# A change to a kernel

A Trainium2 kernel in Tile. Each change is traced through the code before it is run; then its result is given, and at the end why.

## The inputs

From the reference program:

~~~python
D_MODEL = 2048
BATCH = 1
SEQ = 256
DEPTH = 2
N_EVEN = (DEPTH + 1) // 2
N_ODD = DEPTH // 2
DN_ALPHA = (2.0 * DEPTH) ** 0.25
DN_BETA = (8.0 * DEPTH) ** -0.25
LN_EPS = 1e-5
CS_BLOCK = 128
POOL_WIDTH = D_MODEL // 2
POOL_WINDOWS = (2, 4, 8, 16)
POOL_GROUPS = len(POOL_WINDOWS)
POOL_GROUP_DIM = POOL_WIDTH // POOL_GROUPS
SB_HEADS = 8
SB_HEAD_DIM = (D_MODEL - POOL_WIDTH) // SB_HEADS
SB_WIDTH = SB_HEADS * SB_HEAD_DIM
SB_BLOCK = 128
EVEN_IN = POOL_WIDTH + 3 * SB_WIDTH
EVEN_MIX = POOL_WIDTH + SB_WIDTH
SGU_WIDTH = D_MODEL
SGU_GROUPS = 8
SGU_GROUP_DIM = SGU_WIDTH // SGU_GROUPS
SGU_CHUNK = 128
ODD_IN = 2 * SGU_WIDTH
FFN_DIM = 5632
N_EXPERTS = 8
TOP_K = 2
EXPERT_DIM = 1408
kernel_name = 'hybrid_pool_stickbreak_sgu_moe_deepnorm'
_first_inputs = setup_inputs
_narrow_inputs = setup_inputs
~~~

The reference program's inputs, by name, type and shape:

~~~text
x: float32 [1, 256, 2048]
even_w_in: float32 [1, 2048, 4096]
even_pool_w: float32 [1, 4, 256, 256]
even_pool_scale: float32 [1, 1024]
even_w_out: float32 [1, 2048, 2048]
even_ln1_g: float32 [1, 2048]
even_ln1_b: float32 [1, 2048]
even_ffn_w_gu: float32 [1, 2048, 11264]
even_ffn_w_down: float32 [1, 5632, 2048]
even_ln2_g: float32 [1, 2048]
even_ln2_b: float32 [1, 2048]
odd_w_in: float32 [1, 2048, 4096]
odd_sgu_ln_g: float32 [1, 2048]
odd_sgu_ln_b: float32 [1, 2048]
odd_sgu_w: float32 [1, 8, 128, 128]
odd_sgu_b: float32 [1, 8, 128]
odd_w_out: float32 [1, 2048, 2048]
odd_ln1_g: float32 [1, 2048]
odd_ln1_b: float32 [1, 2048]
odd_router: float32 [1, 2048, 8]
odd_moe_w_gu: float32 [1, 8, 2048, 2816]
odd_moe_w_down: float32 [1, 8, 1408, 2048]
odd_ln2_g: float32 [1, 2048]
odd_ln2_b: float32 [1, 2048]
~~~

## The kernel

This version passes the check below. Parts that the changes do not touch are left out, as marked.

~~~python
import math
from contextlib import ExitStack
from functools import partial
import numpy as np
import concourse.bass as bass
import concourse.tile as tile
from concourse import mybir
F32 = mybir.dt.float32
F32R = mybir.dt.float32r
BF16 = mybir.dt.bfloat16
I32 = mybir.dt.int32
AF = mybir.ActivationFunctionType
ALU = mybir.AluOpType
AX = mybir.AxisListType
P = 128
D = 2048
KC = D // P
NT = 2
CB = 512
NCB = D // CB
WINDOWS = (2, 4, 8, 16)
NEXP = 8
FF_BLOCKS = 5632 // CB
EXP_W = (512, 512, 384)
EXP_KC = 1408 // P
ALPHA = 4.0 ** 0.25
EPS = 1e-5
PIECE = 4
HALF = 2
SLIM = 64
SLIMS = 4
REST = NEXP - 1
RSQRT_MAGIC = float(0x5F3759DF)
C_IDENT = 0
C_LT = 128
C_ONE = 256
C_IOTA1 = 384
C_IOTA8 = 512
C_LOWER = 520
C_PLACE = C_LOWER + REST * REST
C_IOTA7 = C_PLACE + REST * REST
C_MAIN = C_IOTA7 + REST + 1
C_NSUF = C_MAIN
C_NONE = C_NSUF + 128
C_NEG = C_NONE + 128
C_BAND = C_NEG + 128
C_ALL = C_BAND + 4 * 384
def make_consts():
    c = np.zeros((P, C_ALL), np.float32)
    i = np.arange(P)
    c[:, C_IDENT:C_IDENT + P] = np.eye(P)
    c[:, C_NSUF:C_NSUF + P] = np.where(i[:, None] >= i[None, :], -1.0, 0.0)
    c[:, C_NONE:C_NONE + P] = -1.0
    c[:, C_NEG:C_NEG + P] = np.where(i[:, None] >= i[None, :], -1e30, 0.0)
    c[:, C_LT:C_LT + P] = i[:, None] < i[None, :]
    c[:, C_ONE:C_ONE + P] = 1.0
    c[:, C_IOTA1:C_IOTA1 + P] = i[None, :] + 1
    c[:, C_IOTA8:C_IOTA8 + NEXP] = np.arange(NEXP)[None, :] - NEXP
    e = np.arange(REST)
    c[:, C_LOWER:C_LOWER + REST * REST] = (e[None, :] < e[:, None]).reshape(1, -1)
    c[:, C_PLACE:C_PLACE + REST * REST] = np.repeat(e, REST)[None, :]
    c[:, C_IOTA7:C_IOTA7 + REST] = e[None, :]
    pos = np.arange(2 * P)
    for g, w in enumerate(WINDOWS):
        cnt = np.minimum(pos + 1, w).astype(np.float32)
        s, t = pos[:, None], pos[None, :]
        m = np.where((s <= t) & (s > t - w), np.float32(1.0) / cnt[None, :], np.float32(0.0))
        m = (m - np.eye(2 * P, dtype=np.float32)).astype(np.float32)
        o = C_BAND + g * 384
        c[:, o:o + 256] = m[:P]
        c[:, o + 256:o + 384] = m[P:, P:]
    return c
class Trunk:
    def __init__(self, ctx, tc, i, out):
        self.ctx, self.tc, self.nc, self.i, self.out = ctx, tc, tc.nc, i, out
    def pool(self, name, bufs=1, side=None, space=None):
        kw = {} if space is None else {"space": space}
        return self.tc.tile_pool(name=name, bufs=bufs, side=side, **kw)
    def acc(self):
        return self.pacc.tile([P, CB], F32, tag="acc", name="acc")
    def ps(self):
        return self.pps.tile([P, CB], F32, tag="ps", name="ps")
    def unit(self, name, dt=F32R, shape=None):
        return self.punit.tile(shape or [P, 8, P], dt, tag="unit", name=name)
    def after(self, ins, fence):
        if fence is not None:
            self.tc.add_manual_dep(ins.ins, fence.ins.name, mybir.DependencyInfo(
                mybir.DependencyClass.NoSync, mybir.DependencyReason.DATA), reason="order")
    def load(self, src, w=CB):
        nc = self.nc
        fence = self.plan.pop(0) if self.plan else None
        src = src.rearrange("p (k n) -> p k n", n=w)
        kc = src.shape[1]
        raw = self.praw.tile([P, kc, w], F32, tag="raw", name="raw")
        wh = self.pw.tile([P, kc, w], F32R, tag="wh", name="wh")
        wl = self.pw.tile([P, kc, w], F32R, tag="wl", name="wl")
        self.issued = nc.sync.dma_start(raw, src)
        nc.scalar.copy(wh, raw)
        self.after(nc.vector.tensor_tensor(wl, raw, wh.bitcast(F32), ALU.subtract), fence)
        return wh, wl, kc
    def loads(self, src, w=CB):
        return [self.load(src[kg], w) for kg in range(src.shape[0])]
    def mm3(self, acc, xh, xl, wh, wl, first, last):
        mm = self.nc.tensor.matmul
        mm(acc, xh, wh, start=first, stop=False)
        mm(acc, xh, wl, start=False, stop=False)
        mm(acc, xl, wh, start=False, stop=last)
    def heads_first(self, groups, lhs, t):
        acc, mm = self.acc(), self.nc.tensor.matmul
        n = sum(g[2] for g in groups)
        k0, late = 0, []
        def remainders():
            for k, wl in late:
                mm(acc, lhs(k, t)[0], wl, start=False, stop=k == n - 1)
            late.clear()
        for wh, wl, kc in groups:
            now = []
            for j in range(kc):
# ... lines 119 to 126 left out
        return acc
    def blocks(self, groups, lhs, tiles, w=CB, between=None, at=8):
        accs = {t: self.acc() for t in tiles}
        n = sum(g[2] for g in groups)
        k0 = 0
        for wh, wl, kc in groups:
            for s in range(0, kc, HALF):
                for t in tiles:
                    for j in range(s, min(s + HALF, kc)):
                        k = k0 + j
                        xh, xl = lhs(k, t)
                        self.mm3(accs[t][:, :w], xh, xl, wh[:, j, :], wl[:, j, :], k == 0, k == n - 1)
                self.step_fill()
                if between is not None and k0 + s + HALF >= at:
                    between()
                    between = None
            k0 += kc
        return accs
    def step_fill(self):
        if self.fill:
            stage = self.fill.pop(0)
            if stage is not None:
                stage()
    def block(self, groups, lhs, t, w=CB, between=None, at=8):
        return self.blocks(groups, lhs, [t], w, between, at)[t]
    def split_evac(self, src, hi, lo):
        self.nc.scalar.copy(hi, src)
        return self.nc.vector.tensor_tensor(lo, src, hi.bitcast(F32), ALU.subtract)
    def transpose4(self, src, n=4):
        ps = self.ps()
        for j in range(n):
            self.nc.tensor.transpose(ps[:, j * P:(j + 1) * P], src[:, j * P:(j + 1) * P], self.ident)
        return ps
    def load_gb(self, g, b):
        res = []
        for v in (g, b):
            cols = []
            for half in range(2):
                r = self.unit("gb", F32, [P, 1024])
                self.nc.sync.dma_start(r, v[half * 1024:(half + 1) * 1024].partition_broadcast(P))
                cols += [r[:, :CB], r[:, CB:]]
            res.append(cols)
        return res
    def stats_tile(self):
        return self.psm.tile([P, NCB, 6], F32, tag="stats", name="stats", bufs=4)
    def rstd(self, stats):
        nc, s = self.nc, self.psm
        mv = s.tile([P, 2], F32, tag="mv", name="mv", bufs=4)
        y = s.tile([P, 1], F32, tag="lny", name="lny", bufs=4)
        nc.vector.bn_aggr(mv, stats)
        v = s.tile([P, 1], F32, tag="lnv", name="lnv", bufs=4)
        w = s.tile([P, 1], F32, tag="lnw", name="lnw", bufs=4)
        q = s.tile([P, 1], F32, tag="lnq", name="lnq", bufs=4)
# ... lines 180 to 186 left out
    def nmr(self, mean, rstd):
        r = self.psm.tile([P, 1], F32, tag="nmr", name="nmr", bufs=4)
        self.nc.vector.scalar_tensor_tensor(r, mean, -1.0, rstd, ALU.mult, ALU.mult)
        return r
    def ln_apply(self, x, mean, rstd, G, B, out=None):
        v = self.nc.vector
        out = x if out is None else out
        v.scalar_tensor_tensor(out, x, mean, G, ALU.subtract, ALU.mult)
        v.scalar_tensor_tensor(out, out, rstd, B, ALU.mult, ALU.add)
    def add_stats(self, t, n, acc, stats, first):
        nc = self.nc
        hs = self.h[t][:, n * CB:(n + 1) * CB]
        if first:
            nc.vector.scalar_tensor_tensor(hs, hs, ALPHA, acc, ALU.mult, ALU.add)
        else:
            nc.vector.tensor_tensor(hs, hs, acc, ALU.add)
        if stats is not None:
            nc.vector.bn_stats(stats[:, n, :], hs)
    def ln_to_lhs(self, t, stats, which, xT):
# ... lines 206 to 210 left out
        for half in range(2):
            xh = self.unit("xh")
            xl = self.unit("xl")
            for q in range(2):
# ... lines 215 to 221 left out
                f = self.pln.tile([P, 4, P], F32, tag="lnT", name="lnT")
# ... lines 223 to 228 left out
    def finish_h(self, G, B):
        v = self.nc.vector
        def piece(t, n, fence):
            hs = self.h[t][:, n * CB:(n + 1) * CB]
            self.after(v.tensor_tensor(hs, hs, G[n], ALU.mult), fence)
            v.tensor_tensor(hs, hs, B[n], ALU.add)
        self.todo = [(t, n, piece) for n in range(NCB) for t in range(NT)]
    def flush(self, fence, k=2):
        for _ in range(min(k, len(self.todo))):
            t, n, piece = self.todo.pop(0)
            piece(t, n, fence)
    @staticmethod
    def lhs_of(xT):
        def lhs(k, t):
            xh, xl = xT[t, k // 8]
            return xh[:, k % 8, :], xl[:, k % 8, :]
        return lhs
    def even_mixer(self):
        nc, i = self.nc, self.i
        xT = {}
        first = []
        def load_x(half, parts):
            raws = {}
# ... lines 252 to 263 left out
        for half in range(2):
            xs = load_x(half, 4 if half == 0 else 2)
            next(xs)
            for k in range(8 * half, 8 * half + 8, 2):
                if half == 0 or k % 4 == 0:
                    next(xs, None)
                o = k % PIECE * CB
                if k == 0:
                    first += [self.load(w0[0, :, j * CB:(j + 1) * CB]) for j in range(2)]
                elif half == 0:
                    first.append(self.load(w0[k // PIECE, :, o:o + 2 * CB]))
                elif o == 0:
                    first.append(self.load(w0[k // PIECE]))
            next(xs, None)
        self.load_consts()
        lhs = self.lhs_of(xT)
        with self.pool("att", side="right") as pa:
            self.pa = pa
            self.ca = pa.tile([P, C_ALL - C_MAIN], F32, tag="ca", name="ca", bufs=1)
# ... lines 283 to 285 left out
            self.poolw = pa.tile([P, 4, 2, 256], F32, tag="poolw", name="poolw", bufs=1)
            self.pscale = pa.tile([P, 8], F32, tag="pscale", name="pscale", bufs=1)
            self.negm = pa.tile([P, P], BF16, tag="negm", name="negm", bufs=1)
            self.identb = pa.tile([P, P], BF16, tag="identb", name="identb", bufs=1)
# ... lines 290 to 293 left out
            for n in range(8):
                groups = first if n == 0 else self.loads(i["even_w_in"][n])
                if n == 2:
                    nc.sync.dma_start(self.ca, i["consts"][:, C_MAIN:C_ALL])
# ... lines 298 to 306 left out
                if n >= 6:
                    p = {}
                both = self.blocks(groups, lhs, range(NT)) if n == 0 else None
                for t in range(NT):
                    acc = both[t] if n == 0 else self.block(groups, lhs, t)
                    if n < 2:
                        nc.scalar.copy(v[t][:, n * CB:(n + 1) * CB], acc)
                    elif n < 6:
                        tok = pa.tile([P, CB], F32, tag="tok", name="tok", bufs=2)
# ... lines 316 to 318 left out
                    else:
                        p[t] = pa.tile([P, CB], F32, tag="p", name="p", bufs=3)
# ... lines 321 to 327 left out
        def mlhs(k, t):
            m = mixA if k < 8 else mixP
            return m[t][0][:, k % 8, :], m[t][1][:, k % 8, :]
        return mlhs
    def attention(self, half, qT, kT, v):
        nc, pa = self.nc, self.pa
        if self.mixA is None:
            self.mixA = {t: (self.unit("mAh"), self.unit("mAl")) for t in range(NT)}
        W = 3 * P
        mm = nc.tensor.matmul
        Zs, As = {}, {}
        def scores(hl):
            Z = Zs[hl] = self.ps()
            mm(Z[:, 0:256], kT[:, hl, 0:P], qT[:, hl, :], start=True, stop=False, skip_group_check=True)
            mm(Z[:, 256:W], kT[:, hl, P:], qT[:, hl, P:], start=False, stop=False, skip_group_check=True)
            mm(Z[:, 0:P], self.identb, self.negm, start=False, stop=False, skip_group_check=True)
            mm(Z[:, 256:W], self.identb, self.negm, start=False, stop=False, skip_group_check=True)
            L = As[hl] = pa.tile([P, W], F32, tag="attL", name="attL", bufs=2)
            nc.scalar.activation(L, Z[:, :W], AF.Abs)
            nc.scalar.activation(L, L, AF.Exp, scale=-1.0)
            nc.scalar.activation(L, L, AF.Ln, bias=1.0)
            nc.vector.scalar_tensor_tensor(L, Z[:, :W], 0.0, L, ALU.max, ALU.add)
        def weights(hl):
            Z, L = Zs[hl], As[hl]
            mm(Z[:, :W], self.nsuf, L, start=False, stop=False, skip_group_check=True)
            mm(Z[:, P:256], self.none, L[:, 256:W], start=False, stop=True, skip_group_check=True)
            a = As[hl] = pa.tile([P, W], F32, tag="atta", name="atta", bufs=2)
            nc.scalar.activation(a, Z[:, :W], AF.Exp)
        def values(hl):
            a = As[hl]
            O = self.ps()
            head = half * 4 + hl
            hs = slice(head * P, (head + 1) * P)
            mm(O[:, 0:256], v[0][:, hs], a[:, 0:256], start=True, stop=False, skip_group_check=True)
            mm(O[:, P:256], v[1][:, hs], a[:, 256:W], start=False, stop=True, skip_group_check=True)
            for t in range(NT):
                hi, lo = self.mixA[t]
                self.split_evac(O[:, t * P:(t + 1) * P], hi[:, head, :], lo[:, head, :])
        S = [None if c == "-" else partial({"s": scores, "w": weights, "v": values}[c[0]], int(c[1])) for c in
             "s0 s1 - w0 w1 v0 s2 v1 s3 - w2 w3 v2 v3".split()]
        return S
    def pool_mixer(self, n, t, p):
        nc, pa = self.nc, self.pa
        mm = nc.tensor.matmul
        if self.mixP is None:
            self.mixP = {}
        dTs = {}
        def means(gl):
# ... lines 376 to 387 left out
            dTs[gl] = pa.tile([P, 2, P], F32, tag="dT", name="dT", bufs=2)
            nc.scalar.copy(dTs[gl], ps[:, 0:256].rearrange("p (c t) -> p c t", c=2))
        def project(gl):
            if t not in self.mixP:
                self.mixP[t] = (self.unit("mPh"), self.unit("mPl"))
            hi, lo = self.mixP[t]
            g = n * 2 + gl
            y = self.ps()
            for d in range(2):
                for c in range(2):
                    mm(y[:, d * P:(d + 1) * P], self.poolw[:, g, c, d * P:(d + 1) * P], dTs[gl][:, c, :],
                       start=d == 0 and c == 0, stop=c == 1, skip_group_check=True)
            for d in range(2):
                ch = g * 2 + d
# ... lines 402 to 407 left out
    def out_proj(self, w, lhs, g, b, router=None, norm=None):
        stats = [self.stats_tile() for _ in range(NT)]
        for n in range(NCB):
            groups = self.loads(w[n])
            if n == NCB - 1:
                G, B = self.load_gb(g, b)
            for t in range(NT):
                step = None
                if router is not None and n:
                    step = lambda: router(t, n - 1)
                elif norm is not None and t and n == NCB - 1:
                    step = lambda: norm(0, stats[0])
                acc = self.block(groups, lhs, t, between=step)
                self.add_stats(t, n, acc, stats[t], True)
                if router is not None and n == NCB - 1:
                    router(t, n)
        if norm is not None:
            norm(1, stats[1])
        return stats, G, B
    def ffn(self, xT, G, B, norm):
        nc, i = self.nc, self.i
        lhs = self.lhs_of(xT)
        stats = [self.stats_tile() for _ in range(NT)]
        with self.pool("ffn", side="right") as pf:
            def gate_up(j):
                accs = {}
                hT = {}
                for u in range(2):
                    groups = self.loads(i["even_ffn_gu"][j, u])
                    for t in range(NT):
                        accs[u, t] = (self.heads_first if j == u == t == 0 else self.block)(groups, lhs, t)
                        if j == 1 or (j == 0 and u == 1):
                            self.flush(self.lo_ins)
                        if u == 1:
                            hT[t] = self.swiglu(pf, accs[0, t], accs[1, t], CB, 4, "f")
                return hT
            def down(j, hT, last):
                groups = [self.loads(i["even_ffn_down"][j, n]) for n in range(NCB)]
                order = [(t, n) for t in range(NT) for n in range(NCB)] if last else \
                        [(t, n) for n in range(NCB) for t in range(NT)]
                G = B = None
                if last:
                    G, B = self.load_gb(i["even_ln2_g"], i["even_ln2_b"])
                for t, n in order:
                    acc = self.block(groups[n], lambda k, t: (hT[t][0][:, k, :], hT[t][1][:, k, :]), t)
                    self.add_stats(t, n, acc, stats[t] if last else None, j == 0)
                    if last and (t, n) in ((1, 0), (1, NCB - 1)):
                        norm(int(n == NCB - 1), stats[int(n == NCB - 1)])
                return G, B
# ... lines 457 to 459 left out
            for j in range(FF_BLOCKS):
                hT = gate_up(j)
                if prev is not None:
                    down(j - 1, prev, False)
                prev = hT
            G, B = down(FF_BLOCKS - 1, prev, True)
        return G, B
    def swiglu(self, pf, gate, up, w, nch, tag):
        nc = self.nc
        s = self.pln.tile([P, CB], F32, tag="lnT", name="silu")
        nc.scalar.activation(s[:, :w], gate[:, :w], AF.Silu)
        nc.vector.tensor_tensor(s[:, :w], s[:, :w], up[:, :w], ALU.mult)
        ps = self.transpose4(s, nch)
        hi = pf.tile([P, 4, P], F32R, tag="hTh", name="hTh", bufs=4 if tag == "f" else 3)
        lo = pf.tile([P, 4, P], F32R, tag="hTl", name="hTl", bufs=4 if tag == "f" else 3)
        pv = ps[:, :w].rearrange("p (c t) -> p c t", c=nch)
        self.lo_ins = self.split_evac(pv, hi[:, :nch, :], lo[:, :nch, :])
        return hi, lo
    def sgu(self, xT, G0, B0):
# ... lines 479 to 481 left out
        with self.pool("sgu", side="right") as pg:
            wT = pg.tile([P, 8, P], F32, tag="sguw", name="sguw", bufs=1)
            bB = self.unit("sgub", F32)
            v = {(t, hf): pg.tile([P, 1024], F32, tag="sguv", name="sguv", bufs=4)
# ... lines 486 to 489 left out
            G = B = None
            for n in range(8):
                groups = self.loads(i["odd_w_in"][n])
                if n == 1:
                    nc.sync.dma_start(wT, i["odd_sgu_w"].rearrange("p (g t) -> p g t", g=8))
# ... lines 495 to 497 left out
                if n == 3:
                    G, B = self.load_gb(i["odd_sgu_ln_g"], i["odd_sgu_ln_b"])
                for t in range(NT):
                    acc = (self.heads_first if n == t == 0 else self.block)(groups, lhs, t)
                    if n < 4:
                        vs = v[t, n // 2][:, (n % 2) * CB:(n % 2 + 1) * CB]
# ... lines 504 to 526 left out
                    else:
                        q = n - 4
                        u = pg.tile([P, CB], F32, tag="sguu", name="sguu", bufs=1)
                        nc.scalar.activation(u, acc, AF.Gelu_apprx_tanh)
                        ps = self.transpose4(u).rearrange("p (c t) -> p c t", c=4)
                        m = self.pln.tile([P, 4, P], F32, tag="lnT", name="sgum")
# ... lines 533 to 539 left out
    def router_prep(self, pm):
        nc, i = self.nc, self.i
        self.gR = pm.tile([P, 2, P], F32, tag="Dt", name="gR", bufs=2)[:, 0, :].rearrange("p (k e) -> p k e", k=KC)
        tmp = self.pln.tile([P, KC * (NEXP + 2)], F32, tag="lnT", name="bR")
        bR = tmp[:, :KC * NEXP].rearrange("p (k e) -> p k e", k=KC)
        cols = tmp[:, KC * NEXP:].rearrange("p (a c) -> p a c", a=2)
        red = pm.tile([P, 2 * NEXP], F32, tag="rred", name="rred", bufs=1)
        self.rows = pm.tile([P, 2 * NEXP], F32, tag="rrows", name="rrows", bufs=1)
# ... lines 548 to 557 left out
    def router_step(self, t, n):
        nc = self.nc
        ps = self.transpose4(self.h[t][:, n * CB:(n + 1) * CB])
        rT = self.pln.tile([P, CB], F32, tag="lnT", name="rT")
        nc.scalar.copy(rT, ps)
        for j in range(4):
            k = n * 4 + j
            nc.tensor.matmul(self.lg[t][:, :NEXP], rT[:, j * P:(j + 1) * P], self.gR[:, k, :],
                             start=k == 0, stop=k == KC - 1)
    def token_parts(self, src, dst, q, fence):
        cs = slice(q * CB, (q + 1) * CB)
        self.nc.scalar.copy(dst[0][:, cs], src)
        self.after(self.nc.vector.tensor_tensor(dst[1][:, cs], src, dst[0][:, cs].bitcast(F32), ALU.subtract), fence)
    def moe(self, pm, stats, G, B):
        nc, tc, i = self.nc, self.tc, self.i
        xtok = {}
        sel, pos1, gg = {}, {}, {}
        gall = pm.tile([P, 3, P], F32R, tag="gg", name="gg", bufs=1)
        self.fold = pm.tile([P, P], F32R, tag="fold", name="fold", bufs=1)
# ... lines 577 to 581 left out
        for t in range(NT):
            gg[t] = gall[:, 0:t + 2:t + 1, :]
        for t in range(NT):
            for half in range(2):
                xtok[t, half] = (self.unit("xth", shape=[P, 1024]), self.unit("xtl", shape=[P, 1024]))
        gates = {}
        for t in range(NT):
# ... lines 589 to 596 left out
            lrow = pm.tile([P, NEXP], F32, tag="lrow", name="lrow", bufs=1)
            logits = pm.tile([P, NEXP], F32, tag="logits", name="logits", bufs=1)
# ... lines 599 to 607 left out
        self.plan += [fence] * 3
        self.keep_busy(8, self.c[:, :CB // 2].bitcast(BF16))
        self.after(nc.vector.tensor_tensor(hs[0], hs[0], G[0], ALU.mult), fence)
        self.after(nc.vector.tensor_tensor(hs[0], hs[0], B[0], ALU.add), fence)
        for t in range(NT):
            pp = self.ps()
            if t == 1:
                mm(pp[:, :NEXP], self.c[:, C_ONE:C_ONE + P], sel[0], start=True, stop=False)
            mm(pp[:, :NEXP], self.c[:, C_LT:C_LT + P], sel[t], start=t == 0, stop=True)
            pos1[t] = pm.tile([P, NEXP], F32, tag="pos1", name="pos1", bufs=2)
            ins = nc.vector.scalar_tensor_tensor(pos1[t], pp[:, :NEXP], 1.0, sel[t], ALU.add, ALU.mult)
            self.after(ins, fence)
        self.keep_busy(6, self.c[:, :CB // 2].bitcast(BF16))
        gat = self.gather(xtok, [pos1[t][:, 0:1] for t in range(NT)], gg, 0, 0, num=1)
        fence = self.last
        for n in range(NCB):
            if n:
                self.after(nc.vector.tensor_tensor(hs[n], hs[n], G[n], ALU.mult), fence)
                self.after(nc.vector.tensor_tensor(hs[n], hs[n], B[n], ALU.add), fence)
            self.token_parts(h0[n], xtok[0, n // 2], n % 2, fence)
            self.token_parts(hs[n], xtok[1, n // 2], n % 2, fence)
        def gate_cols(t, gates, at, num):
            gv = gg[t][:, 1, at:at + 2 * num].rearrange("p (e s) -> p e s", s=2)
            nc.scalar.copy(gv[:, :, 0], gates)
            nc.vector.tensor_tensor(gv[:, :, 1], gates, gv[:, :, 0].bitcast(F32), ALU.subtract)
        for t in range(NT):
            gate_cols(t, gates[t], 0, NEXP)
        cnt = self.ps()
        mm(cnt[:, :NEXP], self.c[:, C_ONE:C_ONE + P], sel[0], start=True, stop=False)
        mm(cnt[:, :NEXP], self.c[:, C_ONE:C_ONE + P], sel[1], start=False, stop=True)
        most = pm.tile([P, 1], I32, tag="most", name="most", bufs=1)
        nc.vector.tensor_reduce(most, cnt[:, :NEXP], AX.X, ALU.max)
        fstats = [self.stats_tile() for _ in range(NT)]
        for q in range(4):
            gat[3](q)
        gat[4]()
        many = pm.tile([P, REST], F32, tag="many", name="many", bufs=1)
        nc.vector.tensor_scalar(many, cnt[:, 1:NEXP], float(SLIM), None, ALU.is_gt)
        def gather(k, num):
            return self.gather(xtok, [posP[t][:, k:k + num] for t in range(NT)], gg, NEXP + k, 0, num=num)
        ids, posP, full = [], [], pm.tile([P, 1], I32, tag="full", name="full", bufs=1)
        def prepare():
            order = self.order(many, pos1, gates, gate_cols, posP, full)
            ins, v = nc.values_load_multi_w_load_instructions(
                order[0:1, :], engines=[mybir.EngineType.SP], min_val=1, max_val=REST)
            self.after(ins[0], self.issued)
            ids.extend(v)
        for n, (p, ahead) in enumerate([(0, (0, 2)), (0, None), (1, (2, 1)), (0, None)]):
            cur = gat
            e = ids[n - 1] if n else 0
            hT = self.expert_up(e, cur, p, None if n else prepare)
            step = None
            if ahead is not None:
                gat = gather(*ahead)
                gat[4]()
                step = gat[3]
            self.expert_down(e, cur, p, hT, n == 0, None, step)
        full_v = nc.values_load(full[0:1, 0:1], min_val=0, max_val=REST)
        with tc.If(full_v < REST - SLIMS + 1) as slim:
            A, d4 = self.gather_slim(xtok, [posP[t][:, REST - SLIMS:] for t in range(NT)])
            for p in range(SLIMS):
                self.slim_expert(ids[REST - SLIMS + p], p, A, d4, gg, NEXP + REST - SLIMS + p,
                                 fstats if p == SLIMS - 1 else None)
        with slim.Else():
            for k in range(REST - SLIMS, REST, 2):
                gat = gather(k, 2)
                gat[4]()
                for q in range(4):
                    gat[3](q)
                for p in range(2):
                    hT = self.expert_up(ids[k + p], gat, p)
                    self.expert_down(ids[k + p], gat, p, hT, False, fstats if k + p == REST - 1 else None)
        G, B = self.load_gb(i["odd_ln2_g"], i["odd_ln2_b"])
        self.final_norm(fstats, G, B)
        most_v = nc.values_load(most[0:1, 0:1], min_val=0, max_val=2 * P)
        with tc.If(most_v > P):
            pr = pm.tile([P, NT, NEXP], F32, tag="pr", name="pr", bufs=1)
            for t in range(NT):
                nc.vector.tensor_copy(pr[:, t, :], pos1[t])
            with tc.For_i(0, NEXP) as e:
                gat = self.gather(xtok, [pr[:, t, 0:1] for t in range(NT)], gg, 0, P, num=1)
                gat[4]()
                for q in range(4):
                    gat[3](q)
                hT = self.expert_up(e, gat, 0)
                self.expert_down(e, gat, 0, hT, False, None)
                sh = self.pln.tile([P, NT, 3 * NEXP], F32, tag="lnT", name="sh")
                for t in range(NT):
                    gv = gg[t][:, 1, :2 * NEXP]
                    nc.vector.tensor_copy(sh[:, t, :NEXP], pr[:, t, :])
                    nc.vector.tensor_copy(sh[:, t, NEXP:], gv.bitcast(F32))
                    nc.vector.tensor_copy(pr[:, t, 0:NEXP - 1], sh[:, t, 1:NEXP])
                    nc.vector.tensor_copy(gv[:, 0:2 * NEXP - 2], sh[:, t, NEXP + 2:3 * NEXP])
            for t in range(NT):
                for n in range(NCB):
                    nc.vector.bn_stats(fstats[t][:, n, :], self.h[t][:, n * CB:(n + 1) * CB])
            self.final_norm(fstats, G, B)
    def final_norm(self, stats, G, B):
        nc = self.nc
        for t in range(NT):
            mean, rstd = self.rstd(stats[t])
            nmr = self.nmr(mean, rstd)
            for n in range(NCB):
                hs = self.h[t][:, n * CB:(n + 1) * CB]
                if n == 0:
                    o2 = self.pw.tile([P, NCB, CB], F32, tag="wh", name="o")
                o = o2[:, n, :]
                if n == 0:
                    self.ln_apply(hs, mean, rstd, G[n], B[n], o)
                else:
                    nc.scalar.activation(o, hs, AF.Identity, bias=nmr, scale=rstd)
                    nc.vector.tensor_tensor(o, o, G[n], ALU.mult)
                    nc.vector.tensor_tensor(o, o, B[n], ALU.add)
                nc.sync.dma_start(self.out[t * P:(t + 1) * P, n * CB:(n + 1) * CB], o)
    def top2(self, logits):
        nc, s = self.nc, self.pm
        vec = nc.vector
        def small(tag, w=NEXP, bufs=2):
            return s.tile([P, w], F32, tag=tag, name=tag, bufs=bufs)
        m8 = small("m8", bufs=1)
        vec.max(m8, logits)
        i8 = self.c[:, C_IOTA8:C_IOTA8 + NEXP]
        eq, idx, ohs = [], [], []
        for r in range(2):
            eq.append(small(f"eq{r}", bufs=1))
            idx.append(small(f"idx{r}", 1, bufs=1))
            ohs.append(small(f"oh{r}", bufs=1))
            vec.scalar_tensor_tensor(eq[r], logits, m8[:, r:r + 1], i8, ALU.is_equal, ALU.mult)
            if r:
# ... lines 737 to 754 left out
    def gather(self, xtok, pos, gg, e, offset, num=2):
        nc, pm = self.nc, self.pm
        mm = nc.tensor.matmul
        Dt = []
        for t in range(NT):
            d = pm.tile([P, 2, P], F32R, tag="Dt", name="Dt", bufs=2)[:, :num, :]
            for p in range(num):
                if offset:
                    nc.vector.tensor_scalar(d[:, p, :], self.iota1, float(offset), pos[t][:, p:p + 1],
                                            ALU.add, ALU.is_equal)
                else:
                    self.last = nc.vector.tensor_scalar(d[:, p, :], self.iota1, pos[t][:, p:p + 1], None,
                                                        ALU.is_equal)
            Dt.append(d)
        xe = {}
        us = {}
        def quarter(q):
            for part in range(2):
                if q % (3 - num) == 0:
                    us[part] = self.unit("xe", shape=[P, (3 - num) * 4, num * P])
                u = us[part][:, q % (3 - num) * 4:q % (3 - num) * 4 + 4, :]
                for r in range(2):
                    ps = self.ps()
                    for j in range(2):
                        o = ps[:, j * num * P:(j + 1) * num * P]
                        c = q * 4 + r * 2 + j
                        cs = slice((c % 8) * P, (c % 8 + 1) * P)
                        for t in range(NT):
                            mm(o, xtok[t, c // 8][part][:, cs], Dt[t].rearrange("p a b -> p (a b)"),
                               start=j == 0 and t == 0, stop=t == 1, skip_group_check=True)
                    nc.scalar.copy(u[:, r * 2:r * 2 + 2, :],
                                   ps[:, :2 * num * P].rearrange("p (c t) -> p c t", c=2))
                xe[q, part] = u
        DTs, gss = [], []
        def slots():
            for p in range(num):
                DT, gs = self.slots([Dt[t][:, p, :] for t in range(NT)], gg, e + p)
                DTs.append(DT)
                gss.append(gs)
        return xe, DTs, gss, quarter, slots
    def slots(self, d, gg, col):
        nc, pm = self.nc, self.pm
        ps = self.ps()
        for t in range(NT):
            nc.tensor.matmul(ps[:, t * 256:(t + 1) * 256], d[t], gg[t], start=t == 0, stop=True,
                             skip_group_check=True)
        DT = pm.tile([P, NT, P], F32R, tag="DT", name="DT", bufs=3)
        pv = ps.rearrange("p (a b) -> p a b", a=2)
        nc.scalar.copy(DT, pv[:, :, 0:P])
        gs = pm.tile([P, 1], F32, tag="gs", name="gs", bufs=4)
        nc.vector.tensor_reduce(gs, pv[:, :, P + 2 * col:P + 2 * col + 2], AX.XY, ALU.add)
        return DT, gs
    def order(self, hv, pos1, gates, gate_cols, posP, full):
        nc, pm = self.nc, self.pm
        v = nc.vector
        R = REST
        def tile(tag, shape, dt=F32, bufs=1):
            return pm.tile(shape, dt, tag=tag, name=tag, bufs=bufs)
        def rows(x):
            return x.unsqueeze(1).to_broadcast([P, R, R])
        def square(c):
            return self.c[:, c:c + R * R].rearrange("p (a b) -> p a b", a=R)
        e7 = self.c[:, C_IOTA7:C_IOTA7 + R]
        rank, a, b = (tile(f"ord{k}", [P, R]) for k in range(3))
        H = tile("ordH", [P, 1])
        ids = tile("ids", [P, R], I32)
        sq, perm = tile("ordsq", [P, R, R]), tile("perm", [P, R, R])
        self.after(v.tensor_reduce(H, hv, AX.X, ALU.add), self.lo_ins)
        v.tensor_copy(full, H)
        v.tensor_tensor(sq, rows(hv), square(C_LOWER), ALU.mult)
        v.tensor_reduce(rank, sq, AX.X, ALU.add)
        v.scalar_tensor_tensor(a, e7, H, rank, ALU.add, ALU.subtract)
        v.tensor_tensor(b, rank, a, ALU.subtract)
        v.tensor_tensor(b, b, hv, ALU.mult)
        v.tensor_tensor(a, a, b, ALU.add)
        v.tensor_tensor(perm, rows(a), square(C_PLACE), ALU.is_equal)
        v.tensor_scalar(b, e7, 1.0, None, ALU.add)
        v.tensor_tensor(sq, perm, rows(b), ALU.mult)
        v.tensor_reduce(b, sq, AX.X, ALU.add)
        v.tensor_copy(ids, b)
        for t in range(NT):
            g = tile("gateP", [P, R], bufs=2)
            x = tile("posP", [P, R], bufs=2)
            for dst, src in ((x, pos1[t]), (g, gates[t])):
                v.tensor_tensor(sq, perm, rows(src[:, 1:NEXP]), ALU.mult)
                v.tensor_reduce(dst, sq, AX.X, ALU.add)
            gate_cols(t, g, 2 * NEXP, R)
            posP.append(x)
        return ids
    def gather_slim(self, xtok, pos):
        nc, pm = self.nc, self.pm
        mm = nc.tensor.matmul
        slots = self.iota1[:, :SLIM].unsqueeze(1).to_broadcast([P, 2, SLIM])
        d4 = []
        for t in range(NT):
            d = pm.tile([P, SLIMS, 2, SLIM], F32R, tag="Dt", name="d4", bufs=2)
            for p in range(SLIMS):
                nc.vector.tensor_scalar(d[:, p], slots, pos[t][:, p:p + 1], None, ALU.is_equal)
            d4.append(d)
        A = []
        w = SLIMS * SLIM
        for c in range(KC):
            if c % 2 == 0:
                u = self.unit("xs", shape=[P, 2, SLIMS, 2, SLIM])
            ps = self.ps()
            cs = slice((c % 8) * P, (c % 8 + 1) * P)
            for part in range(2):
                for t in range(NT):
                    mm(ps[:, part * w:(part + 1) * w], xtok[t, c // 8][part][:, cs], d4[t][:, :, 0, :],
                       start=part == 0 and t == 0, stop=t == 1, skip_group_check=True)
            nc.scalar.copy(u[:, c % 2], ps.rearrange("p (a e s) -> p e a s", a=2, e=SLIMS))
            A.append(u[:, c % 2])
        return A, d4
    def slim_expert(self, e, p, A, d4, gg, col, stats):
        nc, i, pm = self.nc, self.i, self.pm
        mm = nc.tensor.matmul
        def two(groups, lhs, w):
            acc = self.acc()
            n, k0 = sum(g[2] for g in groups), 0
            for wh, wl, kc in groups:
                for j in range(kc):
                    mm(acc[:, :w], lhs(k0 + j), wh[:, j, :], start=k0 + j == 0, stop=False)
                    mm(acc[:, :w], lhs(k0 + j), wl[:, j, :], start=False, stop=k0 + j == n - 1)
                k0 += kc
            return acc
        def fold(acc, w):
            c = self.pln.tile([P, CB], F32R, tag="lnT", name="low")
            nc.scalar.copy(c[:, :w], acc[:, :w])
            mm(acc[:, :w], self.fold, c[:, :w], start=False, stop=True, skip_group_check=True)
        hT = []
        for b, w in enumerate(EXP_W):
            accs = [two(self.loads(i["odd_moe_gu"][e, b * 2 + u] if b < 2 else i["odd_moe_gu2"][e, u], w),
                        lambda k: A[k][:, p], w) for u in range(2)]
            for acc in accs:
                fold(acc, w)
            nch = w // P
            s = self.pln.tile([P, CB], F32, tag="lnT", name="silu")
            nc.scalar.activation(s[:, :w], accs[0][:, :w], AF.Silu)
            nc.vector.tensor_tensor(s[:, :w], s[:, :w], accs[1][:, :w], ALU.mult)
            pv = self.transpose4(s, nch)[:, :w].rearrange("p (c t) -> p c t", c=nch)[:, :, :SLIM]
            h = pm.tile([P, 4, 2, SLIM], F32R, tag="hTh", name="hT2", bufs=3)
            nc.scalar.copy(h[:, :nch, 0, :], pv)
            nc.vector.tensor_tensor(h[:, :nch, 1, :], pv, h[:, :nch, 0, :].bitcast(F32), ALU.subtract)
            hT.append(h)
        DT, gs = self.slots([d4[t][:, p] for t in range(NT)], gg, col)
        for n in range(NCB):
            acc = two(self.down_loads(e, n), lambda k: hT[k // 4][:, k % 4], CB)
            self.scatter(acc, DT, gs, n, False, stats)
    def expert_up(self, e, gat, p, then=None):
        i, pm = self.i, self.pm
        xe = gat[0]
        def lhs(k, t):
            ts = slice(p * P, (p + 1) * P)
            return xe[k // 4, 0][:, k % 4, ts], xe[k // 4, 1][:, k % 4, ts]
        hT = []
        for b, w in enumerate(EXP_W):
            accs = []
            for u in range(2):
                groups = self.loads(i["odd_moe_gu"][e, b * 2 + u] if b < 2 else i["odd_moe_gu2"][e, u], w)
                accs.append(self.block(groups, lhs, 0, w))
            hT.append(self.swiglu(pm, accs[0], accs[1], w, w // P, "m"))
            if then is not None and b == 0:
                then()
        return hT
    def expert_down(self, e, gat, p, hT, first, stats, step=None):
        nc, i, pm = self.nc, self.i, self.pm
        DT, gs = gat[1][p], gat[2][p]
        def lhs(k, t):
            return hT[k // 4][0][:, k % 4, :], hT[k // 4][1][:, k % 4, :]
        for n in range(NCB):
            if step is not None:
                step(n)
            acc = self.block(self.down_loads(e, n), lhs, 0)
            self.scatter(acc, DT, gs, n, first, stats)
    def down_loads(self, e, n):
        groups = []
        for k in range(0, EXP_KC, PIECE):
            o, kc = k * CB * P, min(PIECE, EXP_KC - k)
            src = self.i["odd_moe_down"][e, n][o:o + kc * CB * P].rearrange("(p m) -> p m", p=P)
            groups.append(self.load(src))
        return groups
    def scatter(self, acc, DT, gs, n, first, stats):
        nc, pm = self.nc, self.pm
        yh = pm.tile([P, CB], F32R, tag="yh", name="yh", bufs=1)
        yl = pm.tile([P, CB], F32R, tag="yl", name="yl", bufs=1)
        nc.scalar.mul(yh, acc, gs)
        nc.vector.scalar_tensor_tensor(yl, acc, gs, yh.bitcast(F32), ALU.mult, ALU.subtract)
        for t in range(NT):
            ps = self.ps()
            nc.tensor.matmul(ps, DT[:, t, :], yh, start=True, stop=False)
            nc.tensor.matmul(ps, DT[:, t, :], yl, start=False, stop=True)
            self.add_stats(t, n, ps, None if stats is None else stats[t], first)
    def load_consts(self):
        nc, i = self.nc, self.i
        nc.sync.dma_start(self.c, i["consts"][:, 0:C_MAIN])
        nc.sync.dma_start(self.lncols, i["ln_cols"][:, :4 * KC].rearrange("p (a c) -> p a c", a=4))
    def keep_busy(self, n, src):
        ps = self.ps()
        for _ in range(n):
            self.nc.tensor.matmul(ps, src[:, :P], src, start=True, stop=True)
    def build(self):
        nc, ctx, i = self.nc, self.ctx, self.i
        e = ctx.enter_context
        pc = e(self.pool("const"))
        self.psm = e(self.pool("small"))
        self.pln = e(self.pool("ln", 2))
        self.praw = e(self.pool("raw", 5))
        self.pw = e(self.pool("w", 4))
        self.punit = e(self.pool("units", 17))
        self.pacc = e(self.pool("acc", 4, space=bass.MemoryType.PSUM))
        self.pps = e(self.pool("ps", 4, space=bass.MemoryType.PSUM))
        self.c = pc.tile([P, C_MAIN], F32, tag="c", name="c")
        self.plan = []
        self.fill = []
        self.lncols = pc.tile([P, 4, KC], F32, tag="lncols", name="lncols")
        self.ident = self.c[:, C_IDENT:C_IDENT + P]
        self.iota1 = self.c[:, C_IOTA1:C_IOTA1 + P]
        nc.scalar.preload_act_table_set("natural_log_exp_and_others")
        zeros = self.unit("zeros", BF16, [P, CB])
        nc.vector.memset(zeros, 0.0)
        self.keep_busy(10, zeros)
        mlhs = self.even_mixer()
        ph = e(self.pool("h", side="right"))
        self.h = [ph.tile([P, D], F32, tag=f"h{t}", name=f"h{t}") for t in range(NT)]
        for t in range(NT):
            nc.sync.dma_start(self.h[t], i["x"][t * P:(t + 1) * P, :])
        xT, yT = {}, {}
        _, G, B = self.out_proj(i["even_w_out"], mlhs, i["even_ln1_g"], i["even_ln1_b"],
                                norm=lambda t, stats: self.ln_to_lhs(t, stats, 0, xT))
        G, B = self.ffn(xT, G, B, lambda t, stats: self.ln_to_lhs(t, stats, 1, yT))
        mlhs = self.sgu(yT, G, B)
        pm = e(self.pool("moe", side="right"))
        self.pm = pm
        self.router_prep(pm)
        stats, G, B = self.out_proj(i["odd_w_out"], mlhs, i["odd_ln1_g"], i["odd_ln1_b"], self.router_step)
        self.moe(pm, stats, G, B)
def trunk_kernel(tc, i, out):
    with ExitStack() as ctx:
        Trunk(ctx, tc, i, out).build()
def pack_cols(w, cols, width):
    n = w.shape[0] // (P * PIECE)
    v = np.stack([w[:, c:c + width] for c in cols])
    v = v.reshape(len(cols), n, PIECE, P, width)
    return np.ascontiguousarray(v.transpose(0, 1, 3, 2, 4)).reshape(len(cols), n, P, PIECE * width)
def layouts(x, even_w_in, even_pool_w, even_pool_scale, even_w_out, even_ln1_g, even_ln1_b,
# ... lines 1000 to 1014 left out
    wo = pack_cols(even_w_out[0], range(0, D, CB), CB)
    a["even_w_out"] = np.ascontiguousarray(np.roll(wo, wo.shape[1] // 2, axis=1))
    for n, v in (("even_ln1_g", even_ln1_g), ("even_ln1_b", even_ln1_b), ("even_ln2_g", even_ln2_g),
                 ("even_ln2_b", even_ln2_b), ("odd_ln1_g", odd_ln1_g), ("odd_ln1_b", odd_ln1_b),
# ... lines 1019 to 1037 left out
    gu = odd_moe_w_gu[0]
    a["odd_moe_gu"] = np.stack([pack_cols(gu[x], [0, ed, CB, ed + CB], CB) for x in range(NEXP)])
    a["odd_moe_gu2"] = np.stack([pack_cols(gu[x], [2 * CB, ed + 2 * CB], EXP_W[2]) for x in range(NEXP)])
    wd = odd_moe_w_down[0].reshape(NEXP, EXP_KC, P, NCB, CB)
    a["odd_moe_down"] = np.concatenate(
# ... lines 1043 to 1045 left out
def build_nc(shapes):
    import concourse.bacc as bacc
    nc = bacc.Bacc("TRN2", target_bir_lowering=False, num_devices=1, dynamic_dma_scratch_size=1024)
    i = {n: nc.dram_tensor(f"in_{n}_dram", s, F32, kind="ExternalInput").ap() for n, s in shapes.items()}
    out = nc.dram_tensor("out_0_dram", (NT * P, D), F32, kind="ExternalOutput").ap()
    with tile.TileContext(nc) as tc:
        trunk_kernel(tc, i, out)
    return nc
def kernel(**inputs):
    from concourse.bass_utils import run_bass_kernel_spmd as run
    a = layouts(**{n: np.asarray(v) for n, v in inputs.items()})
    nc = build_nc({n: v.shape for n, v in a.items()})
    r = run(nc, [{f"in_{n}_dram": v for n, v in a.items()}], core_ids=[0])
    return r.results[0]["out_0_dram"].reshape(1, NT * P, D)
~~~

## The check

Each version is built for the chip and then run in the instruction-level simulator with its race detector on. The run must end, and the outputs must be finite and agree with the reference within bounds. A version can fail by a data race, a semaphore race, a deadlock, NaN or inf, wrong values, a read of memory that it has not written, or a refusal by the build. The simulator fills memory that was never written with NaN and refuses most reads of bytes that still belong to an earlier tile. Tile gives a tile its slot at its first write; tiles of one tag take their slots in the order in which the code first writes them, while other ready work may be reordered; a deadlock over slots is found when the kernel is built. The race detector takes semaphore waits and drains, with what follows from them, as order. Queue order serves between TensorE's matmuls and transposes, except in the row-tile case below; on another engine it does not order a compute instruction's write after an earlier compute instruction's read, whatever the distance. It also counts as data races, when nothing orders them, two engines on one PSUM bank and 32-partition quadrant, reads included; two matmuls from different row tiles of one tiling mode into one bank and quadrant; and two Pool instructions in which different Q7 cores both read or both write the same 16 partitions, the cores being counted from each operand's start partition. A wait on an engine's compute instruction covers its earlier compute instructions. Most reads of SBUF or PSUM bytes last written under another tensor's name are refused, padding included.

## Change 1, to the kernel above

~~~diff
--- before.py
+++ after.py
@@ -663,11 +663,12 @@
                 step = gat[3]
             self.expert_down(e, cur, p, hT, n == 0, None, step)
         full_v = nc.values_load(full[0:1, 0:1], min_val=0, max_val=REST)
+        early = self.loads(i["odd_moe_gu"][ids[REST - SLIMS], 0])
         with tc.If(full_v < REST - SLIMS + 1) as slim:
             A, d4 = self.gather_slim(xtok, [posP[t][:, REST - SLIMS:] for t in range(NT)])
             for p in range(SLIMS):
                 self.slim_expert(ids[REST - SLIMS + p], p, A, d4, gg, NEXP + REST - SLIMS + p,
-                                 fstats if p == SLIMS - 1 else None)
+                                 fstats if p == SLIMS - 1 else None, None if p else early)
         with slim.Else():
             for k in range(REST - SLIMS, REST, 2):
                 gat = gather(k, 2)
@@ -675,7 +676,7 @@
                 for q in range(4):
                     gat[3](q)
                 for p in range(2):
-                    hT = self.expert_up(ids[k + p], gat, p)
+                    hT = self.expert_up(ids[k + p], gat, p, early=None if k + p > REST - SLIMS else early)
                     self.expert_down(ids[k + p], gat, p, hT, False, fstats if k + p == REST - 1 else None)
         G, B = self.load_gb(i["odd_ln2_g"], i["odd_ln2_b"])
         self.final_norm(fstats, G, B)
@@ -865,7 +866,7 @@
             nc.scalar.copy(u[:, c % 2], ps.rearrange("p (a e s) -> p e a s", a=2, e=SLIMS))
             A.append(u[:, c % 2])
         return A, d4
-    def slim_expert(self, e, p, A, d4, gg, col, stats):
+    def slim_expert(self, e, p, A, d4, gg, col, stats, early):
         nc, i, pm = self.nc, self.i, self.pm
         mm = nc.tensor.matmul
         def two(groups, lhs, w):
@@ -883,7 +884,7 @@
             mm(acc[:, :w], self.fold, c[:, :w], start=False, stop=True, skip_group_check=True)
         hT = []
         for b, w in enumerate(EXP_W):
-            accs = [two(self.loads(i["odd_moe_gu"][e, b * 2 + u] if b < 2 else i["odd_moe_gu2"][e, u], w),
+            accs = [two(early if early is not None and b == u == 0 else self.up_loads(e, b, u),
                         lambda k: A[k][:, p], w) for u in range(2)]
             for acc in accs:
                 fold(acc, w)
@@ -900,7 +901,7 @@
         for n in range(NCB):
             acc = two(self.down_loads(e, n), lambda k: hT[k // 4][:, k % 4], CB)
             self.scatter(acc, DT, gs, n, False, stats)
-    def expert_up(self, e, gat, p, then=None):
+    def expert_up(self, e, gat, p, then=None, early=None):
         i, pm = self.i, self.pm
         xe = gat[0]
         def lhs(k, t):
@@ -910,7 +911,7 @@
         for b, w in enumerate(EXP_W):
             accs = []
             for u in range(2):
-                groups = self.loads(i["odd_moe_gu"][e, b * 2 + u] if b < 2 else i["odd_moe_gu2"][e, u], w)
+                groups = early if early is not None and b == u == 0 else self.up_loads(e, b, u)
                 accs.append(self.block(groups, lhs, 0, w))
             hT.append(self.swiglu(pm, accs[0], accs[1], w, w // P, "m"))
             if then is not None and b == 0:
@@ -926,6 +927,9 @@
                 step(n)
             acc = self.block(self.down_loads(e, n), lhs, 0)
             self.scatter(acc, DT, gs, n, first, stats)
+    def up_loads(self, e, b, u):
+        i = self.i
+        return self.loads(i["odd_moe_gu"][e, b * 2 + u] if b < 2 else i["odd_moe_gu2"][e, u], EXP_W[b])
     def down_loads(self, e, n):
         groups = []
         for k in range(0, EXP_KC, PIECE):
~~~

### Trace

1. The hunks, in order.
- Hunk 1: adds `early = self.loads(i["odd_moe_gu"][ids[REST - SLIMS], 0])` between the `values_load` of `full` and the `tc.If`, and passes `early` to `slim_expert` for p = 0. Touches tags `raw` (pool `raw`, 5 slots), `wh` and `wl` (pool `w`, 4 slots each), the register value `ids[3]`, and the SP, Scalar and Vector queues.
- Hunk 2: the Else branch passes `early` to `expert_up` unless `k + p > REST - SLIMS`.
- Hunk 3: `slim_expert` gains the parameter `early`.
- Hunk 4: `slim_expert` uses `early` for b = u = 0, otherwise `up_loads(e, b, u)`.
- Hunk 5: `expert_up` gains `early=None`.
- Hunk 6: `expert_up` makes the same choice as hunk 4.
- Hunk 7: new helper `up_loads`. No PSUM tile, explicit semaphore or tile shape changes anywhere.

2. Does `up_loads` return what the inline expression returned? The source is the same, `odd_moe_gu[e, b * 2 + u] if b < 2 else odd_moe_gu2[e, u]`. The width is `EXP_W[b]`, and the callers' `w` comes from `enumerate(EXP_W)`: 512, 512, 384. They agree for b = 0, 1, 2.

3. Is `early` the right weight block? REST = 7 and SLIMS = 4, so the index is `ids[3]`. Block 0 is `b * 2 + u` at b = u = 0, and `loads` defaults to `w=CB` = 512 = `EXP_W[0]`.
- Slim branch: p = 0 runs expert `ids[3]` and gets `early`; p = 1, 2, 3 run `ids[4..6]` and get None.
- Else branch: k runs 3, 5. k + p = 3 is not above 3 and gets `early`; 4, 5 and 6 get None.
- The two other callers, the four-expert loop and the `For_i` body, pass no `early` and load as before.
Each branch consumes the block exactly once, with the expert it was loaded for.

4. Is `ids[3]` available at the new place? `prepare` runs inside the first `expert_up` (n = 0, b = 0) and does `ids.extend(v)` with the seven values of `order[0:1, :]`, loaded with `engines=[mybir.EngineType.SP]`. The DMA in `load` is `nc.sync.dma_start(raw, src)`, on SP. The loop above the new line already indexes DRAM with `ids[n - 1]` at the same top level. The range `min_val=1, max_val=REST` keeps the index inside the 8 experts.

5. How many slots does `early` take? `pack_cols` gives n = 2048 // (128·4) = 4 groups of `[128, 4·512]`. So `loads` makes 4 `raw`, 4 `wh` and 4 `wl` tiles, each [128, 4, 512] of 4 bytes, 8 KiB a partition. That is the size these tags already have, so SBUF does not grow. The count does matter: `self.pw = e(self.pool("w", 4))`, so `early` holds all 4 `wh` slots and all 4 `wl` slots when the If is entered.

6. Can the four pairs be written before the If? The previous holders are the tiles of the last `expert_down` (n = 3 of the loop). `down_loads` makes 3 groups for each column block (kc = 4, 4, 3 of EXP_KC = 11), read by `self.block` matmuls traced above the new line. Those matmuls need nothing from `early`. Each `raw` tile is read by `nc.scalar.copy(wh, raw)` and the `tensor_tensor` into `wl`, both before the If, and is then free. All eight split tiles can therefore be written with no reader inside the If having run.

7. Neighbours of the added instructions. On Scalar the four copies follow `nc.scalar.mul(yh, acc, gs)` of the last `scatter`. On Vector the four subtractions follow `add_stats`. They share no tile with these. `self.plan.pop(0) if self.plan else None` gives no fence: the three entries of `self.plan += [fence] * 3` were taken by the first loads of expert 0, and the other additions to `plan` are in lines left out. `self.issued` is read only in `prepare`, which has already run. The operands are those of every `load`: an F32 DMA into SBUF, an SBUF copy into F32R and an SBUF subtraction.

8. Who writes the bytes before the first read? `wh` and `wl` of `early` are written in full, `[P, kc, w]`, under the names `wh` and `wl`, at the top level on every path. The reads `wh[:, j, :]` and `wl[:, j, :]` for j = 0..3 in groups 0..3 are TensorE reads inside a branch. Tiles written outside and read inside this If exist in the printed code: `xtok`, `posP` and `gg`. Tile draws the dependency from the tile's access history, so the read follows the write through a generated wait.

9. The suspicion: with every `wh`/`wl` slot held, can a branch get a slot for its next load? Slim branch, p = 0, b = 0: u = 0 reads `early` groups 0..3 in `two`. Then u = 1 calls `up_loads(e, 0, 1)`, which creates four new `wh` and four new `wl` tiles inside the If body. Their matmuls feed `accs[1]`, which `fold` and the Silu product need. The first of them needs a slot at `nc.scalar.copy(wh, raw)`, and no slot is free unless an `early` tile has been released.

10. When is an `early` tile released? A tile's release depends on all of its accessors. The accessors of `early` are the top-level writers, the matmuls in `slim_expert` and the matmuls in the Else branch's `expert_up`. The tile belongs to the scope outside the If, and the If with its Else is scheduled as one unit that outside instructions cannot interleave with. The release can thus stand only after the whole If/Else. Placing it after the slim matmuls would leave the Else readers uncovered. Inside the slim body the tag has 0 free slots for the whole body. The same holds in the Else body, where `expert_up` at b = 0, u = 1 asks for `wh` after reading `early`.

11. The cycle. The If cannot finish until the u = 1 copy into a new `wh` runs. That copy needs a slot, the slot needs the release of an `early` tile, and the release needs the If to finish. Before the change no `wh` or `wl` tile was read across the boundary, so the body had all four slots. The `raw` tag is not involved, since step 6 frees it. The cycle does not depend on `full_v`, because both bodies are scheduled at build time.

12. Remaining places. `final_norm` takes `o2` under tag `wh` after the If, and the `For_i` loads come later still; both lie past the blocked point. `gather_slim` and `gather` use `Dt`, `unit` and `ps`, whose counts are unchanged.

13. Weighing. Indices, widths, operand legality and write-before-read all close in steps 2 to 8, so wrong values, NaN and a race are not indicated. The one fault found is the slot cycle of steps 9 to 11: four of four `wh`/`wl` slots are held across the If while both bodies allocate from those tags. It is the same on every schedule and arises while the kernel is built, before any simulation. The expected outcome is a deadlock over slots reported at build.

Verdict before the run: it deadlocks (chance of passing: 30 in 100).

### Result

The version deadlocked.

~~~text
DeadlockException: Deadlock detected!
Tile wh_12404 (needed by I-12407, InstTensorCopy from kernel.py::98) is waiting for a slot of tag 'wh' (without tag= or offset=, a tile's tag is its name) of pool 'w' (bufs=4); all of that tag's slots are held by wh_12232, wh_12238, wh_12244, wh_12250.
Tile raw_12483 (needed by I-12486, InstDMACopy from kernel.py::97) is waiting for a slot of tag 'raw' (without tag= or offset=, a tile's tag is its name) of pool 'raw' (bufs=5); all of that tag's slots are held by raw_12403, raw_12409, raw_12415, raw_12421, raw_12477.
If the tiles on a line above must be live at the same time, raise bufs= for their tag or give some of them another tag.
  line 1061, in kernel: nc = build_nc({n: v.shape for n, v in a.items()})
  line 1055, in build_nc: with tile.TileContext(nc) as tc:
~~~

## Trying a fix

Steps 9 to 11 found it: wh_12232, wh_12238, wh_12244 and wh_12250 are `early`'s four groups. wh_12404, wanted by I-12407, is the next block's first split. The five listed raw tiles queue behind it, so raw_12483 waits too. `early` must leave slots free.

~~~diff
--- before.py
+++ after.py
@@ -664,5 +664,5 @@
             self.expert_down(e, cur, p, hT, n == 0, None, step)
         full_v = nc.values_load(full[0:1, 0:1], min_val=0, max_val=REST)
-        early = self.loads(i["odd_moe_gu"][ids[REST - SLIMS], 0])
+        early = [self.load(i["odd_moe_gu"][ids[REST - SLIMS], 0][kg]) for kg in range(2)]
         with tc.If(full_v < REST - SLIMS + 1) as slim:
             A, d4 = self.gather_slim(xtok, [posP[t][:, REST - SLIMS:] for t in range(NT)])
@@ -885,5 +885,5 @@
         hT = []
         for b, w in enumerate(EXP_W):
-            accs = [two(early if early is not None and b == u == 0 else self.up_loads(e, b, u),
+            accs = [two(self.up_loads(e, b, u, early),
                         lambda k: A[k][:, p], w) for u in range(2)]
             for acc in accs:
@@ -912,5 +912,5 @@
             accs = []
             for u in range(2):
-                groups = early if early is not None and b == u == 0 else self.up_loads(e, b, u)
+                groups = self.up_loads(e, b, u, early)
                 accs.append(self.block(groups, lhs, 0, w))
             hT.append(self.swiglu(pm, accs[0], accs[1], w, w // P, "m"))
@@ -928,7 +928,9 @@
             acc = self.block(self.down_loads(e, n), lhs, 0)
             self.scatter(acc, DT, gs, n, first, stats)
-    def up_loads(self, e, b, u):
+    def up_loads(self, e, b, u, early=None):
         i = self.i
-        return self.loads(i["odd_moe_gu"][e, b * 2 + u] if b < 2 else i["odd_moe_gu2"][e, u], EXP_W[b])
+        src = i["odd_moe_gu"][e, b * 2 + u] if b < 2 else i["odd_moe_gu2"][e, u]
+        head = early if early is not None and b == u == 0 else []
+        return head + [self.load(src[kg], EXP_W[b]) for kg in range(len(head), src.shape[0])]
     def down_loads(self, e, n):
         groups = []
~~~

Two early groups hold two `wh` and two `wl` slots across the If, and two of each stay for the bodies. `two` and `block` finish one group before the next, so later groups can rotate through two slots. Groups 2 and 3 are appended in order, which keeps the values. SBUF does not grow. The remaining risk is how Tile handles a rotating tag partly held across both branches; it looks small. Chance of passing: 86 in 100.

The patched version passed the check.

The run confirms that two hoisted groups leave both bodies enough slots to be built; it does not show whether three would, and the patched version was not run on a chip. The patch cures the fault for the check and adds no order. It gives up half of the hoist: groups 2 and 3 of the block load inside each body. The printed code shows no other place to mend.

## Why change 1 failed

The rule that decides: a tile written above a Tile `If` and read in both of its branches keeps its slot while a body is scheduled, even after that body's own matmuls have read it. The rule is inferred from the build's message, which still lists `early`'s tiles as holders when the next block asks for a `wh`. The message does not say whether the slim body's matmuls on `early` had been scheduled by then, but nothing in the printed code makes them wait for that `wh`. Before the change no `wh` or `wl` tile crossed into the If, so the bodies' loads had all four slots of each tag.

On a chip. The build stops while the instructions are being ordered, so no program exists and nothing reaches a chip.

The trace in hindsight. Steps 9 to 11 decided it, on step 5's count of 4 tiles against 4 slots. Step 10 inferred the release point from the scheduling of If/Else as one unit; the message settles that the slots stay held. Step 11's "The `raw` tag is not involved" holds for the cycle and for the `raw` tiles of `early`, but it missed a consequence: loads inside the body fill all 5 `raw` slots behind the blocked copy. Step 7's "no fence" rested partly on left-out writes to `plan`. Step 10's claim about the Else body was not shown by the failing run, whose message names a single waiting `wh` tile; the patched version changes both bodies at once, so its pass does not test the Else alone.

To carry over. When loads are hoisted above a Tile `If` and read in both branches, count their tiles per tag against `bufs`. They keep their slots inside the block, so the bodies need free slots left for their own tiles of that tag.
